# A change to a kernel

A Trainium2 kernel in raw Bass. Each change is traced through the code before it is run; then its result is given, and at the end why.

## The inputs

From the reference program:

~~~python
D_MODEL = 1024
BATCH = 1
SEQ = 512
DEPTH = 2
N_A_LAYERS = DEPTH // 2
N_B_LAYERS = DEPTH - N_A_LAYERS
CONV_WIDTH = 3
HEAD_DIM = 128
KV_HEADS = D_MODEL // HEAD_DIM
DILATION_GROUPS = ((128, 1), (512, 4), (2048, 16))
N_GROUPS = len(DILATION_GROUPS)
Q_HEADS = N_GROUPS * KV_HEADS
ATTN_WIDTH = KV_HEADS * HEAD_DIM
ROPE_DIMS = HEAD_DIM // 4
ROPE_THETA = 500000.0
PEER_HEADS = 8
PEER_N_KEYS = 128
PEER_N_EXPERTS = PEER_N_KEYS ** 2
PEER_KEY_DIM = 256
PEER_HALF = PEER_KEY_DIM // 2
PEER_TOPK = 16
PEER_SELECTED = PEER_HEADS * PEER_TOPK
PEER_TOKEN_BLOCK = 128
PLE_DIM = 256
NORM_EPS = 1e-6
kernel_name = "yoco_shortconv_dilated_attn_peer"
_drawn_inputs = setup_inputs
def setup_inputs(seed: int = 0) -> dict:
    key = jax.random.key(seed)
    ks = jax.random.split(key, 24)
    f32 = jnp.float32
    def w(k, shape, fan_in):
        return jax.random.normal(k, shape, f32) * (fan_in ** -0.5)
    def gain(k, shape):
        return 1.0 + 0.01 * jax.random.normal(k, shape, f32)
    offsets = jax.random.randint(ks[2], (BATCH, 1), 0, 4096, dtype=jnp.int32)
    positions = offsets + jnp.arange(SEQ, dtype=jnp.int32)[None, :]
    return {
        "x": jax.random.normal(ks[0], (BATCH, SEQ, D_MODEL), f32),
        "p": jax.random.normal(ks[1], (DEPTH, BATCH, SEQ, PLE_DIM), f32),
        "positions": positions,
        "a_norm": gain(ks[3], (N_A_LAYERS, D_MODEL)),
        "a_w_in": w(ks[4], (N_A_LAYERS, D_MODEL, 3 * D_MODEL), D_MODEL),
        "a_conv": w(ks[5], (N_A_LAYERS, CONV_WIDTH, D_MODEL), CONV_WIDTH),
        "a_w_out": w(ks[6], (N_A_LAYERS, D_MODEL, D_MODEL), D_MODEL),
        "kv_norm": gain(ks[7], (D_MODEL,)),
        "w_kv": w(ks[8], (D_MODEL, 2 * ATTN_WIDTH), D_MODEL),
        "k_norm": gain(ks[9], (HEAD_DIM,)),
        "b_norm": gain(ks[10], (N_B_LAYERS, D_MODEL)),
        "b_w_q": w(ks[11], (N_B_LAYERS, D_MODEL, Q_HEADS * HEAD_DIM), D_MODEL),
        "q_norm": gain(ks[12], (N_B_LAYERS, HEAD_DIM)),
        "b_w_o": w(ks[13], (N_B_LAYERS, ATTN_WIDTH, D_MODEL), ATTN_WIDTH),
        "ffn_norm": gain(ks[14], (DEPTH, D_MODEL)),
        "peer_w_q": w(ks[15], (DEPTH, D_MODEL, PEER_HEADS * PEER_KEY_DIM), D_MODEL),
        "peer_sub_keys": w(ks[16], (DEPTH, PEER_HEADS, 2, PEER_N_KEYS, PEER_HALF), PEER_HALF),
        "peer_u": w(ks[17], (DEPTH, PEER_N_EXPERTS, D_MODEL), D_MODEL),
        "peer_v": w(ks[18], (DEPTH, PEER_N_EXPERTS, D_MODEL), PEER_TOPK),
        "ple_norm": gain(ks[19], (DEPTH, D_MODEL)),
        "ple_w_gate": w(ks[20], (DEPTH, D_MODEL, D_MODEL), D_MODEL),
        "ple_w_proj": w(ks[21], (DEPTH, PLE_DIM, D_MODEL), PLE_DIM),
    }
def setup_inputs(seed=0):
    import zlib
    import numpy as np
    out = dict(_drawn_inputs(seed))
    spreads = {}
    factors = {'a_norm': 3.351,
     'kv_norm': 31.06,
     'k_norm': 24.703,
     'b_norm': 30.61,
     'q_norm': 34.332,
     'ffn_norm': 34.536,
     'ple_norm': 177.314}
    for name, (base, spread) in spreads.items():
        noise = np.random.default_rng([zlib.crc32(name.encode()), seed]).standard_normal(out[name].shape)
        drawn = base * np.exp(spread * noise) if base else spread * noise
        out[name] = __import__('jax').numpy.asarray(drawn.astype(out[name].dtype))
    for name, factor in factors.items():
        out[name] = (out[name] * factor).astype(out[name].dtype)
    return out
~~~

## The kernel

This version passes the check below. Parts that the changes do not touch are left out, as marked.

~~~python
from contextlib import ExitStack
import numpy as np
import concourse.bass as bass
from concourse import mybir
P = 128
ALU = mybir.AluOpType
ACT = mybir.ActivationFunctionType
F32 = mybir.dt.float32
F32R = mybir.dt.float32r
BF16 = mybir.dt.bfloat16
I32 = mybir.dt.int32
U32 = mybir.dt.uint32
AX_X = mybir.AxisListType.X
D = 1024
SEQ = 512
TT = SEQ // P
DK = D // P
CONV_W = 3
DH = 128
KVH = D // DH
GROUPS = 3
# ... lines 22 to 25 left out
PH = 8
NKEY = 128
TOPK = 16
# ... lines 29 to 35 left out
BODY = 4
CREDITS = 32
GT = 32
QUAD = 4
TWO_PI = 2.0 * np.pi
class Counter:
    def __init__(self, sem, credits=0):
        self.sem = sem
        self.base = credits
class Chain:
    def __init__(self, counter):
        self.counter = counter
        self.n = 0
    def link(self, eng, ins):
        ins.then_inc(self.counter.sem, 1)
        self.n += 1
        eng.wait_ge(self.counter.sem, self.counter.base + self.n)
    def close(self):
        self.counter.base += self.n
        self.n = 0
    def rewind(self, eng):
        eng.sem_inc(self.counter.sem, -self.n)
        self.n = 0
class Kernel:
    def __init__(self, nc, ctx, a):
        self.nc, self.ctx, self.a = nc, ctx, a
        self.counters = {}
        self.raw = self.tensor("raw", [P, RAW, CHUNK])
        self.chunks = 0
        self.raw_landed = [self.counter(f"raw_landed{s}").sem for s in range(RAW)]
# ... lines 66 to 72 stand in the diff
        self.ident = self.tensor("ident", [P, P])
        self.zero = self.tensor("zero", [P, 1])
        self.gains = self.tensor("gains", [P, 7, DK])
        self.iota = self.tensor("iota", [P, P])
        self.acts = nc.dram_tensor("expert_acts", (NKEY, P, SEQ), F32, kind="Internal").ap()
        self.gates = nc.dram_tensor("expert_gates", (SEQ // GT, P, NKEY, GT), F32, kind="Internal").ap()
        self.dve = Chain(self.counter("dve_step"))
    def counter(self, name, credits=0):
        if name not in self.counters:
            self.counters[name] = Counter(self.ctx.enter_context(self.nc.semaphore(name)), credits)
        return self.counters[name]
    def tensor(self, name, shape, dt=F32, ctx=None):
        return (ctx or self.ctx).enter_context(self.nc.sbuf_tensor(name, shape, dt))
    def banks(self, name, ctx, n, shape=(P, 512), dt=F32):
        return [ctx.enter_context(self.nc.psum_tensor(f"{name}{b}", list(shape), dt)) for b in range(n)]
    def load_chunk(self, sp, src, i, k):
# ... lines 89 to 93 left out
        sp.dma_start(out, src).then_inc(self.raw_landed[slot], 16)
# ... lines 95 to 110 left out
    def split_hi(self, act, used, i, k):
# ... lines 112 to 115 left out
        act.activation(self.hi[:, c % SPLIT, :], self.raw[:, c % RAW, :], ACT.Copy).then_inc(self.hi_ready, 1)
    def split_lo(self, dve, i, k):
        c = self.chunks + k
        dve.wait_ge(self.hi_ready, i * BODY + (c + 1))
        dve.tensor_tensor(self.lo[:, c % SPLIT, :], self.raw[:, c % RAW, :],
                          self.hi[:, c % SPLIT, :].bitcast(F32), ALU.subtract).then_inc(self.lo_ready, 1)
# ... lines 122 to 136 left out
        self.hi = self.tensor(f"w_hi_{tag}", [P, SPLIT, CHUNK], F32R, ctx)
        self.lo = self.tensor(f"w_lo_{tag}", [P, SPLIT, CHUNK], F32R, ctx)
# ... lines 139 to 171 left out
    def rsqrt_steps(self, dve, act_sqrt, v, y, t):
        ch = self.dve
# ... lines 174 to 179 left out
    def norm(self, tag, gain, h_hi, h_lo):
# ... lines 181 to 185 left out
        turned = self.counter("norm_turned")
        hi_done = self.counter("norm_hi")
        lo_done = self.counter("norm_lo")
        with ExitStack() as ctx:
# ... lines 190 to 192 left out
            bank = self.banks(f"turn_{tag}", ctx, 4)
# ... lines 194 to 232 left out
        hi_done = self.counter("rows_hi")
        lo_done = self.counter("rows_lo")
# ... lines 235 to 297 left out
    def product_rows(self, tag, h_hi, h_lo, total, src, next_src, finish):
        done = self.counter("rows_done")
        out = self.counter("rows_out")
        with ExitStack() as ctx:
            self.split_tensors(ctx, tag)
            bank = self.banks(f"acc_{tag}", ctx, 8)
            with self.nc.Block() as block:
# ... lines 305 to 321 left out
                def _(pe):
                    def chunk(i, k):
                        self.chunk_split(pe, i, k)
                        s = (self.chunks + k) % SPLIT
                        for m in range(TT):
                            if k % 2 == 0:
                                pe.wait_ge(out.sem, i * (TT * BODY // 2) + (out.base + (k // 2 - 2) * TT + m + 1))
                            for kk in range(DK // 2):
# ... lines 330 to 332 left out
                                last = self.three(pe, bank[(k // 2) % 2 * TT + m][:], h_hi[:, h, t], h_lo[:, h, t],
# ... lines 334 to 339 left out
    def peer(self, layer, next_src):
# ... lines 341 to 346 left out
        with ExitStack() as ctx:
# ... lines 348 to 351 left out
            with ExitStack() as q_ctx:
                qT = self.tensor(f"qT{layer}", [P, 2 * PH * SEQ], ctx=q_ctx)
# ... lines 354 to 359 left out
    def sub_scores(self, layer, qT, sub):
# ... lines 361 to 364 left out
        with ExitStack() as ctx:
            keys = self.tensor(f"keys{layer}", [P, 2 * PH, NKEY], ctx=ctx)
            bank = self.banks(f"sub_acc{layer}", ctx, 4)
            with self.nc.Block() as block:
# ... lines 369 to 372 left out
                def _(act):
                    for n in range(fills):
                        act.wait_ge(done.sem, done.base + n + 1)
                        act.activation(sub[:, n * 512:(n + 1) * 512], bank[n % 4][:], ACT.Copy).then_inc(out.sem, 1)
                    act.wait_ge(out.sem, out.base + fills)
                @block.tensor
                def _(pe):
                    pe.wait_ge(keys_sem.sem, keys_sem.base + 16)
                    for n in range(fills):
# ... lines 382 to 384 left out
                        for j in range(4):
                            hp = pair * 4 + j
                            last = pe.matmul(bank[n % 4][:, j * NKEY:(j + 1) * NKEY],
                                             qT[:, hp * SEQ + m * P:hp * SEQ + (m + 1) * P], keys[:, hp, :],
                                             start=True, stop=True)
                        last.then_inc(done.sem, 1)
# ... lines 391 to 393 left out
    def router(self, ctx, layer, sub, best, picks):
# ... lines 395 to 406 left out
        hot2 = self.tensor(f"hot_times_key{layer}", [P, 2, TOPK, TOPK], ctx=ctx)
# ... lines 408 to 413 left out
        def one(dve, unit):
# ... lines 415 to 432 left out
            link(dve, dve.tensor_reduce(picks[:, :, bass.ds(unit * TOPK, TOPK)], hot2[:], AX_X, ALU.add))
            link(dve, dve.tensor_copy(best[:, bass.ds(unit, 1), :].rearrange("p a s -> p (a s)"), top[:]))
        return one
    def expert_acts(self, layer, h_hi, h_lo, u_src, sub, v):
        c = self.counter
        total = NKEY // 2
        half = total // BODY // 2
        done, out = c("turned_done"), c("turned_out")
        ring_sem = [c(f"ring_stored{r}") for r in range(2)]
        routed, exped, gated, turned_n, turned_out, rounded, g_lo_n = (
            c(n) for n in ("routed", "gate_exp", "gated", "pick_turned", "pick_out", "gate_hi", "gate_lo"))
# ... lines 444 to 449 stand in the diff
            t = lambda n, s, dt=F32: self.tensor(f"{n}{layer}", s, dt, ctx)
            self.split_tensors(ctx, f"pu{layer}")
            best = t("best", [P, UNITS, TOPK])
            picks = t("picks", [P, 2, UNITS * TOPK])
            ring = t("acts_ring", [P, 2, 2 * SEQ])
            small = t("gate_small", [P, 2, UNITS])
            turned = t("picks_turned", [P, 4, SEQ])
            g_hi = t("gate_hi_t", [P, SEQ], F32R)
            bank = self.banks(f"acc_pu{layer}", ctx, 4)
            qbank = self.banks(f"quad{layer}", ctx, 4)
            route = self.router(ctx, layer, sub, best, picks)
            gt = sub[:].rearrange("p (r i t) -> p r i t", r=2, t=GT)
# ... lines 462 to 467 stand in the diff
                return i * (NQ * BODY) + (base + (k - H) * NQ + q)
            with self.nc.Block() as block:
                @block.sync
                def _(sp):
                    def put(i, k):
                        sp.wait_ge(out.sem, i * (2 * BODY) + (out.base + 2 * k + 2))
                        sp.dma_start(self.acts[bass.ds((i * BODY + k) * 2, 2)].rearrange("b p t -> p b t"),
                                     ring[:, k % 2, :].rearrange("p (b t) -> p b t", b=2)).then_inc(ring_sem[k % 2].sem, 16)
                    def put_gates(i, k):
                        if k % 2:
                            sp.wait_ge(quad_out.sem, at_quad(quad_out.base, i, k, NQ))
# ... lines 479 to 492 left out
                    src = self.v_src(v)
                    self.load_first(sp, total, lambda k: src(0, k))
                    for r in range(2):
                        sp.wait_ge(ring_sem[r].sem, ring_sem[r].base + 16 * (total // 2))
                        sp.wait_ge(g_stored[r].sem, g_stored[r].base + 16 * half)
                @block.gpsimd
                def _(pool):
                    pool.wait_ge(turned_out.sem, turned_out.base + 2)
                    with pool.Fori(0, half) as i:
                        for k in range(H, H + BODY):
                            for q in range(NQ):
                                pool.wait_ge(hot2.sem, at_quad(hot2.base - 1, i, k, q))
                                at = i * (NQ * QUAD * BODY) + ((k - H) * NQ + q) * QUAD
                                pool.tensor_tensor(diff[:, q % 2], iota4,
                                                   turned[:, 1, bass.ds(at, QUAD)].unsqueeze(2).to_broadcast([P, QUAD, P]),
                                                   ALU.subtract).then_inc(diffed.sem, 1)
                @block.scalar
                def _(act):
                    def split(i, k):
                        self.split_hi(act, (done, 2), i, k)
                    def gelu(i, k):
                        for b in range(2):
# ... lines 515 to 518 left out
                            act.activation(ring[:, k % 2, b * SEQ:(b + 1) * SEQ], bank[n % 4][:], ACT.Gelu).then_inc(out.sem, 1)
                    def hot(i, k):
                        for q in range(NQ):
                            act.wait_ge(diffed.sem, at_quad(diffed.base + 1, i, k, q))
                            act.activation(diff[:, q % 2], diff[:, q % 2], ACT.Abs).then_inc(absed.sem, 1)
                            act.wait_ge(absed.sem, at_quad(absed.base + 1, i, k, q))
                            act.wait_ge(quad.sem, at_quad(quad.base + 1 - NQ, i, k, q))
                            act.activation(oh2[:, q], diff[:, q % 2], ACT.Relu, bias=1.0, scale=-1.0).then_inc(hot2.sem, 1)
                    def gates_out(i, k):
                        if k % 2 == 0:
                            act.wait_ge(g_stored[k // 2 % 2].sem, i * 16 + g_stored[k // 2 % 2].base)
                        for q in range(NQ):
                            act.wait_ge(quad.sem, at_quad(quad.base + 1, i, k, q))
                            at = ((k % 2) * NQ + q) * QUAD
                            act.activation(gt[:, k // 2 % 2, :, at:at + QUAD].rearrange("p i t -> p t i"),
                                           qbank[q][:].rearrange("p (t i) -> p t i", t=QUAD), ACT.Copy).then_inc(quad_out.sem, 1)
# ... lines 535 to 540 left out
                    act.activation(best[:], best[:], ACT.Exp).then_inc(exped.sem, 1)
                    for n in range(3):
                        act.wait_ge(turned_n.sem, turned_n.base + n + 1)
                        act.activation(turned[:, n, :], qbank[n][:], ACT.Copy).then_inc(turned_out.sem, 1)
                    act.activation(g_hi[:], qbank[2][:], ACT.Copy).then_inc(rounded.sem, 1)
# ... lines 546 to 558 left out
                def _(dve):
                    ch = self.dve
                    self.split_lo(dve, 0, 0)
                    with dve.Fori(0, half) as i:
# ... lines 563 to 566 left out
                        ch.rewind(dve)
                    ch.link(dve, dve.tensor_copy(small[:, 0, :], best[:, :, 0:1].rearrange("p u a -> p (u a)")))
                    ch.link(dve, dve.tensor_tensor(best[:], best[:], small[:, 0, :].unsqueeze(2).to_broadcast([P, UNITS, TOPK]), ALU.subtract))
                    dve.sem_inc(routed.sem, 1)
                    dve.wait_ge(exped.sem, exped.base + 1)
                    ch.link(dve, dve.tensor_reduce(small[:, 0, :], best[:], AX_X, ALU.add))
                    ch.link(dve, dve.reciprocal(small[:, 1, :], small[:, 0, :]))
                    dve.tensor_tensor(best[:], best[:], small[:, 1, :].unsqueeze(2).to_broadcast([P, UNITS, TOPK]), ALU.mult).then_inc(gated.sem, 1)
                    dve.wait_ge(rounded.sem, rounded.base + 1)
# ... lines 576 to 588 stand in the diff
                            self.split_lo(dve, i, k + 1)
                            hot(i, k)
                    for k in range(H, H + BODY):
                        if k + 1 < H + BODY:
# ... lines 593 to 595 left out
                def _(pe):
                    def products(i, k):
                        self.turned_chunk(pe, bank, h_hi, h_lo, done, out, i, k)
                    def quads(i, k):
                        for q in range(NQ):
                            pe.wait_ge(hot1.sem, at_quad(hot1.base + 1, i, k, q))
                            pe.wait_ge(hot2.sem, at_quad(hot2.base + 1, i, k, q))
                            pe.wait_ge(quad_out.sem, at_quad(quad_out.base + 1 - NQ, i, k, q))
                            for r in range(QUAD):
                                for part in range(2):
                                    last = pe.matmul(qbank[q][:, r * P:(r + 1) * P], oh1[:, q, part, r, :], oh2[:, q, r, :],
                                                     start=part == 0, stop=part == 1)
                            last.then_inc(quad.sem, 1)
# ... lines 609 to 612 left out
                    for n, src in enumerate((picks[:, 0, :], picks[:, 1, :], best[:].rearrange("p u s -> p (u s)"))):
                        if n == 0:
                            pe.wait_ge(gated.sem, gated.base + 1)
                        for m in range(TT):
                            last = pe.transpose(qbank[n][:, m * P:(m + 1) * P], src[:, m * P:(m + 1) * P], self.ident[:])
                        last.then_inc(turned_n.sem, 1)
                    pe.wait_ge(rounded.sem, rounded.base + 1)
                    with pe.Fori(0, half - 1) as i:
                        for k in range(H, H + BODY):
                            quads(i, k)
                            products(i, k + 1)
                    for k in range(H, H + BODY):
                        quads(half - 1, k)
                        if k + 1 < H + BODY:
                            products(half - 1, k + 1)
            self.dve.close()
# ... lines 629 to 635 stand in the diff
    def expert_sum(self, layer, v, next_src):
        nc = self.nc
        c = self.counter
        G = NKEY // 8
        BODY2 = 2 * BODY
        done, out, a_n, a_hi_n, a_lo_n = (c(n) for n in ("ys_done", "ys_added", "a_gated", "a_hi_ready", "a_lo_ready"))
        a_in = [c(f"a_in{r}") for r in range(2)]
        src = self.v_src(v)
        ch = self.chunks
        with ExitStack() as ctx:
# ... lines 646 to 650 left out
            bank = self.banks(f"y{layer}", ctx, 8)
            def pairs(eng, step):
                with eng.Fori(0, G // 2) as i:
                    for k in range(BODY2):
                        step(i, k)
# ... lines 656 to 666 left out
            def hi(act, i, k):
                act.wait_ge(self.raw_landed[(ch + k) % RAW], i * (16 * BODY2 // RAW) + 16 * ((ch + k) // RAW + 1))
                act.wait_ge(done.sem, i * (TT * BODY2) + (done.base + TT * (k + 1 - SPLIT)))
                act.activation(self.hi[:, (ch + k) % SPLIT, :], self.raw[:, (ch + k) % RAW, :], ACT.Copy).then_inc(self.hi_ready, 1)
            def lo(dve, i, k):
                dve.wait_ge(self.hi_ready, i * BODY2 + (ch + k + 1))
                dve.tensor_tensor(self.lo[:, (ch + k) % SPLIT, :], self.raw[:, (ch + k) % RAW, :],
                                  self.hi[:, (ch + k) % SPLIT, :].bitcast(F32), ALU.subtract).then_inc(self.lo_ready, 1)
            with nc.Block() as block:
                @block.sync
                def _(sp):
                    def load_a(g, j):
                        sp.dma_start(a_raw[:, j], self.acts[bass.ds(g * 8 + 4 * j, 4)].rearrange("i p t -> p i t")).then_inc(a_in[j].sem, 16)
# ... lines 680 to 686 left out
                    def load_v(i, k):
                        sp.wait_ge(self.lo_ready, i * BODY2 + (ch + k + 1))
                        slot = (ch + k) % RAW
                        sp.dma_start(self.raw[:, slot, :].rearrange("p (b n) -> p b n", b=4),
                                     src(i * 2 + k // 4, k % 4)).then_inc(self.raw_landed[slot], 16)
# ... lines 692 to 702 left out
                def _(act):
                    def a_split(i, g, j):
                        act.wait_ge(a_n.sem, i * 4 + (a_n.base + 2 * g + j + 1))
                        act.activation(a_hi[:, g % 2, 4 * j:4 * j + 4, :], a_raw[:, j], ACT.Copy).then_inc(a_hi_n.sem, 1)
                    def first():
# ... lines 708 to 718 left out
                def _(dve):
# ... lines 720 to 727 left out
                    def first():
# ... lines 729 to 732 left out
                    def follow(i, k, last):
                        if not last:
                            (a_split if k % 2 else a_gate)(i, k // 4 + 1, k // 2 % 2)
                        if k % 2:
                            half = k // 2 % 2
                            for m in range(TT):
                                dve.wait_ge(done.sem, i * (TT * BODY2) + (done.base + TT * k + m + 1))
                                at = self.x[:, m, half * 512:half * 512 + 512]
# ... lines 741 to 744 left out
                def _(pe):
                    def chunk(i, k):
# ... lines 747 to 751 left out
                        for m in range(TT):
# ... lines 753 to 755 left out
                            for e in range(4):
                                j = 4 * (k % 2) + e
                                w = slice(e * 512, (e + 1) * 512)
                                last = self.three(pe, bank[half * TT + m][:], a_hi[:, r, j, t], a_lo[:, r, j, t],
# ... lines 760 to 767 left out
        chain = self.dve
# ... lines 769 to 803 left out
        at = self.x[:, m, bass.ds(nb * 512, 512)]
        return dve.tensor_tensor(at, at, bank, ALU.add)
    def ple(self, layer, next_src):
# ... lines 807 to 811 left out
        with ExitStack() as ctx:
# ... lines 813 to 817 left out
            with ExitStack() as ctx2:
# ... lines 819 to 822 left out
                with nc.Block() as block:
# ... lines 824 to 844 left out
                    def _(pe):
                        pe.wait_ge(lo_n.sem, lo_n.base + 2)
                        for n in range(8):
                            m, nb = divmod(n, 2)
                            for k in range(KP):
                                t_, w = slice(m * P, (m + 1) * P), slice(nb * 512, (nb + 1) * 512)
                                last = self.three(pe, bank[n][:], pt_hi[:, k, t_], pt_lo[:, k, t_], wp_hi[:, k, w], wp_lo[:, k, w],
# ... lines 852 to 870 left out
    def rope_tables(self, ctx):
        nc, a, ch = self.nc, self.a, self.dve
# ... lines 873 to 884 left out
        with ExitStack() as ctx2:
# ... lines 886 to 889 left out
            with nc.Block() as block:
# ... lines 891 to 897 left out
                def _(pool):
# ... lines 899 to 901 left out
                    pool.iota(diff[:], pattern=[[-1, SEQ]], base=SEQ, channel_multiplier=1).then_inc(const.sem, 1)
# ... lines 903 to 908 left out
                    for n in range(2):
                        mask = self.masks[n + 1]
# ... lines 911 to 914 left out
                def _(dve):
                    link = lambda ins: ch.link(dve, ins)
                    dve.wait_ge(const.sem, const.base + HALF + 2)
                    for n, d in enumerate(DILATIONS[1:]):
                        mask = self.masks[n + 1]
                        link(dve.tensor_scalar(dif2[:], diff[:], d - 1, None, ALU.bitwise_and))
                        link(dve.tensor_scalar(mask[:], dif2[:], 0.0, None, ALU.is_equal))
                        dve.tensor_scalar(mask[:], mask[:], -1.0, -LOWEST, ALU.add, ALU.mult).then_inc(made.sem, 1)
# ... lines 923 to 945 left out
    def head_norm_rope(self, tag, buf, heads, gain):
        ch = self.dve
        sq, root_in, root = (self.counter(n) for n in ("head_squares", "head_root_in", "head_root"))
        with ExitStack() as ctx:
# ... lines 950 to 953 left out
            with self.nc.Block() as block:
# ... lines 955 to 963 left out
                def _(dve):
                    link = lambda ins: ch.link(dve, ins)
                    for m in range(TT):
# ... lines 967 to 970 left out
                        dve.tensor_scalar(v, ss, 1.0 / DH, EPS, ALU.mult, ALU.add).then_inc(root_in.sem, 1)
                        self.rsqrt_steps(dve, lambda v, t: dve.wait_ge(root.sem, root.base + m + 1), v, y, r)
                        link(dve.tensor_tensor(x3, x3, y.unsqueeze(2).to_broadcast([P, heads, DH]), ALU.mult))
                        link(dve.tensor_tensor(x3, x3, gain.to_broadcast([P, heads, DH]), ALU.mult))
# ... lines 975 to 977 left out
                        for n, (xx, w) in enumerate(((x1, c), (x2, s), (x2, c), (x1, s))):
                            link(dve.tensor_tensor(rot[:, n], xx, w, ALU.mult))
                        link(dve.tensor_tensor(x1, rot[:, 0], rot[:, 1], ALU.subtract))
                        link(dve.tensor_tensor(x2, rot[:, 2], rot[:, 3], ALU.add))
# ... lines 982 to 988 stand in the diff
            bank = self.banks(f"turn_{tag}", ctx, 4)
# ... lines 990 to 1016 stand in the diff
        wk, wv, wq, wo = part(a["w_k"]), part(a["w_v"]), part(a["b_w_q"]), part(a["b_w_o"])
        with ExitStack() as ctx:
            self.rope_tables(ctx)
            kT = self.tensor("kT", [P, KVH * SEQ], ctx=ctx)
            v_sb = self.tensor("v_sb", [P, TT, D], ctx=ctx)
            with ExitStack() as c2:
# ... lines 1023 to 1025 left out
                k_sb = self.tensor("k_sb", [P, TT, D], ctx=c2)
                copy_to = lambda dst: lambda dve, nb, m, bank: dve.tensor_copy(dst[:, m, bass.ds(nb * 512, 512)], bank)
                self.product_rows("k", h_hi, h_lo, 4, wk, wv, copy_to(k_sb))
                self.product_rows("v", h_hi, h_lo, 4, wv, wq, copy_to(v_sb))
                self.head_norm_rope("k", k_sb, KVH, self.qk_gain[:, 0:1, :])
                self.turn("k", k_sb, lambda act, k, bank: act.activation(kT[:, k * SEQ:(k + 1) * SEQ], bank, ACT.Copy))
            with ExitStack() as c2:
                q_sb = self.tensor("q_sb", [P, TT, GROUPS * D], ctx=c2)
                with ExitStack() as c3:
                    h_hi = self.tensor("h_hi_q", [P, DK, SEQ], F32R, c3)
                    h_lo = self.tensor("h_lo_q", [P, DK, SEQ], F32R, c3)
                    self.norm("q", 2, h_hi, h_lo)
# ... lines 1038 to 1061 stand in the diff
            top, neg, den, inv = (st[:, n, :] for n in range(4))
            def spans(m):
# ... lines 1064 to 1169 stand in the diff
                                                            self.masks[g][:, at:at + hi - lo], ALU.mult, ALU.add)
# ... lines 1171 to 1203 stand in the diff
        stored = self.counter("x_stored")
        with self.nc.Block() as block:
            @block.sync
            def _(sp):
                sp.dma_start(out.rearrange("(t p) d -> p t d", p=P), self.x[:]).then_inc(stored.sem, 16)
                sp.wait_ge(stored.sem, 16)
def build(nc, a, out):
    with ExitStack() as ctx:
        k = Kernel(nc, ctx, a)
        first = lambda w: lambda c: w[bass.ds(c, 1)].rearrange("a p n -> p a n")
# ... lines 1214 to 1227 left out
def kernel(x, p, positions, a_norm, a_w_in, a_conv, a_w_out, kv_norm, w_kv, k_norm, b_norm, b_w_q, q_norm, b_w_o,
# ... lines 1229 to 1259 left out
    for name, value in arrays.items():
        value = np.ascontiguousarray(value)
# ... lines 1262 to 1267 left out
~~~

## The check

Each version is built for the chip and then run in the instruction-level simulator with its race detector on. The run must end, and the outputs must be finite and agree with the reference within bounds. A version can fail by a data race, a semaphore race, a deadlock, NaN or inf, wrong values, a read of memory that it has not written, or a refusal by the build. The simulator fills memory that was never written with NaN and refuses most reads of bytes that still belong to an earlier tile.

## Change 1, to the kernel above

~~~diff
--- before.py
+++ after.py
@@ -66,7 +66,7 @@
         self.hi_ready = self.counter("hi_ready").sem
         self.lo_ready = self.counter("lo_ready").sem
         for name in ("turned_done", "turned_out", "rows_done", "rows_out", "ring_stored0", "ring_stored1",
-                     "quad_done", "quad_out", "hot2_ready", "gates_stored0", "gates_stored1", "ys_done", "ys_added", "at_q_turned", "at_scores",
+                     "quad_done", "quad_out", "hot1_ready", "hot2_ready", "gates_stored0", "gates_stored1", "ys_done", "ys_added", "at_scores",
                      "at_masked", "at_w_turned", "at_w_out", "at_values", "at_out", "at_weights"):
             self.counter(name, CREDITS)
         self.x = self.tensor("x_res", [P, TT, D])
@@ -444,6 +444,7 @@
         hot1, hot2, diffed, absed, quad, quad_out = (
             c(n) for n in ("hot1_ready", "hot2_ready", "diff_ready", "abs_ready", "quad_done", "quad_out"))
         g_stored = [c(f"gates_stored{r}") for r in range(2)]
+        staged = c("picks_staged")
         NQ = 4
         assert (total // 2) * NQ * QUAD == SEQ
         with ExitStack() as ctx:
@@ -462,6 +463,7 @@
             oh1 = t("hot1", [P, NQ, 2, QUAD, P], F32R)
             oh2 = t("hot2", [P, NQ, QUAD, P], F32R)
             diff = t("key_less_i2", [P, 2, QUAD, P])
+            now = t("picks_now", [P, 2, 4, NQ * QUAD])
             iota4 = self.iota[:].unsqueeze(1).to_broadcast([P, QUAD, P])
             H = half * BODY
             def at_quad(base, i, k, q):
@@ -576,13 +578,17 @@
                     dve.tensor_tensor(turned[:, 3, :], turned[:, 2, :], g_hi[:].bitcast(F32), ALU.subtract).then_inc(g_lo_n.sem, 1)
                     dve.wait_ge(g_lo_n.sem, g_lo_n.base + 1)
                     def hot(i, k):
+                        dve.wait_ge(hot1.sem, at_quad(hot1.base + 1 - NQ, i, k, -1))
+                        at = i * (NQ * QUAD * BODY) + (k - H) * NQ * QUAD
+                        dve.tensor_copy(now[:, k % 2], turned[:, :, bass.ds(at, NQ * QUAD)]).then_inc(staged.sem, 1)
+                        dve.wait_ge(staged.sem, i * BODY + (staged.base + k - H + 1))
                         for q in range(NQ):
                             dve.wait_ge(quad.sem, at_quad(quad.base + 1 - NQ, i, k, q))
                             for r in range(QUAD):
-                                at = i * (NQ * QUAD * BODY) + (((k - H) * NQ + q) * QUAD + r)
+                                t = q * QUAD + r
                                 for part in range(2):
-                                    last = dve.tensor_scalar(oh1[:, q, part, r, :], self.iota[:], turned[:, 0, bass.ds(at, 1)],
-                                                             turned[:, 2 + part, bass.ds(at, 1)], ALU.is_equal, ALU.mult)
+                                    last = dve.tensor_scalar(oh1[:, q, part, r, :], self.iota[:], now[:, k % 2, 0, t:t + 1],
+                                                             now[:, k % 2, 2 + part, t:t + 1], ALU.is_equal, ALU.mult)
                             last.then_inc(hot1.sem, 1)
                     with dve.Fori(0, half - 1) as i:
                         for k in range(H, H + BODY):
@@ -629,7 +635,7 @@
             nq = SEQ // QUAD
             for s, n in ((done, 2 * total), (out, 2 * total), (ring_sem[0], 16 * (total // 2)), (ring_sem[1], 16 * (total // 2)),
                          (routed, 1), (exped, 1), (gated, 1), (turned_n, 3), (turned_out, 3), (rounded, 1), (g_lo_n, 1),
-                         (hot1, nq), (hot2, nq), (diffed, nq), (absed, nq), (quad, nq), (quad_out, nq),
+                         (staged, total // 2), (hot1, nq), (hot2, nq), (diffed, nq), (absed, nq), (quad, nq), (quad_out, nq),
                          (g_stored[0], 16 * half), (g_stored[1], 16 * half)):
                 s.base += n
             self.chunks += total
@@ -982,7 +988,7 @@
             ch.close()
             for s in (sq, root_in, root):
                 s.base += TT
-    def turn(self, tag, src, put_hi, put_lo=None):
+    def turn(self, tag, src, put_hi, put_lo=None, slices=DK):
         turned, hi_done, lo_done = (self.counter(n) for n in ("turn_turned", "turn_hi", "turn_lo"))
         last_done = lo_done if put_lo else hi_done
         with ExitStack() as ctx:
@@ -990,27 +996,27 @@
             with self.nc.Block() as block:
                 @block.scalar
                 def _(act):
-                    for k in range(DK):
+                    for k in range(slices):
                         act.wait_ge(turned.sem, turned.base + k + 1)
                         put_hi(act, k, bank[k % 4][:]).then_inc(hi_done.sem, 1)
                 @block.vector
                 def _(dve):
                     if put_lo:
-                        for k in range(DK):
+                        for k in range(slices):
                             dve.wait_ge(hi_done.sem, hi_done.base + k + 1)
                             put_lo(dve, k, bank[k % 4][:]).then_inc(lo_done.sem, 1)
                 @block.tensor
                 def _(pe):
-                    for k in range(DK):
+                    for k in range(slices):
                         if k >= 4:
                             pe.wait_ge(last_done.sem, last_done.base + k - 3)
                         for m in range(TT):
                             last = pe.transpose(bank[k % 4][:, m * P:(m + 1) * P], src[:, m, k * P:(k + 1) * P], self.ident[:])
                         last.then_inc(turned.sem, 1)
-            turned.base += DK
-            hi_done.base += DK
+            turned.base += slices
+            hi_done.base += slices
             if put_lo:
-                lo_done.base += DK
+                lo_done.base += slices
     def attention_mixer(self, next_src):
         a = self.a
         part = lambda w: lambda c: w[bass.ds(c, 1)].rearrange("a p n -> p a n")
@@ -1038,24 +1044,27 @@
                     self.product_rows("q", h_hi, h_lo, 12, wq, wo, copy_to(q_sb))
                 self.head_norm_rope("q", q_sb, GROUPS * KVH, self.qk_gain[:, 1:2, :])
                 o_sb = q_sb[:, :, 0:D]
-                self.attend(q_sb, kT, v_sb, o_sb)
+                with ExitStack() as c3:
+                    qT_all = self.tensor("qT_all", [P, GROUPS * KVH * SEQ], ctx=c3)
+                    self.turn("q", q_sb, lambda act, k, bank: act.activation(qT_all[:, k * SEQ:(k + 1) * SEQ], bank, ACT.Copy),
+                              slices=GROUPS * KVH)
+                    self.attend(qT_all, kT, v_sb, o_sb, q_sb[:, :, D:])
                 h_hi = self.tensor("o_hi", [P, DK, SEQ], F32R, c2)
                 h_lo = self.tensor("o_lo", [P, DK, SEQ], F32R, c2)
                 self.turn("o", o_sb, lambda act, k, bank: act.activation(h_hi[:, k, :], bank, ACT.Copy),
                           lambda dve, k, bank: dve.tensor_tensor(h_lo[:, k, :], bank, h_hi[:, k, :].bitcast(F32), ALU.subtract))
                 self.product_rows("o", h_hi, h_lo, 4, wo, next_src, self.add_to_x)
-    def attend(self, q_sb, kT, v_sb, o_sb):
+    def attend(self, qT_all, kT, v_sb, o_sb, room):
         nc, ch = self.nc, self.dve
-        names = ("at_staged", "at_q_turned", "at_q_out", "at_scores", "at_masked", "at_max", "at_exp",
+        names = ("at_staged", "at_scores", "at_masked", "at_max", "at_exp",
                  "at_weights", "at_w_turned", "at_w_out", "at_values", "at_out")
-        staged, q_turned, q_out, scores, masked, maxed, exped, weights, w_turned, w_out, values, out = (self.counter(n) for n in names)
+        staged, scores, masked, maxed, exped, weights, w_turned, w_out, values, out = (self.counter(n) for n in names)
         with ExitStack() as ctx:
             t = lambda n, s: self.tensor(n, s, F32, ctx)
-            qh = t("q_head", [P, TT, GROUPS, DH])
-            qT = t("q_head_turned", [P, GROUPS, SEQ])
-            S = t("scores_row", [P, 2, 2 * P + 2 * SEQ])
-            W = t("weights_sum", [P, 2, SEQ])
-            wT = t("weights_turned", [P, 2, SEQ])
+            qT = t("q_head_turned", [P, 2, GROUPS, SEQ])
+            S = room[:, 0:2, 0:2 * P + 2 * SEQ]
+            W = room[:, 2, 0:2 * SEQ].rearrange("p (r k) -> p r k", r=2)
+            wT = room[:, 3, 0:2 * SEQ].rearrange("p (r k) -> p r k", r=2)
             st = t("softmax_stat", [P, 4, TT])
             sets = [self.banks(f"s{r}_", ctx, GROUPS) for r in range(2)]
             w_bank, o_bank = self.banks("wv", ctx, 2)
@@ -1064,106 +1073,97 @@
                 w = (m + 1) * P
                 g0 = 0 if m else P
                 return [(g0, 2 * P, g0), (2 * P, 2 * P + w, SEQ - w), (2 * P + w, 2 * P + 2 * w, SEQ - w)]
+            def pairs(eng, head, chain=None):
+                with eng.Fori(0, KVH // 2 - 1) as i:
+                    if chain:
+                        chain.close()
+                    head(i, 0, True)
+                    head(i, 1, True)
+                    if chain:
+                        chain.rewind(eng)
+                head(KVH // 2 - 1, 0, True)
+                head(KVH // 2 - 1, 1, False)
             with nc.Block() as block:
                 @block.gpsimd
                 def _(pool):
-                    with pool.Fori(0, KVH) as h:
-                        pool.wait_ge(q_turned.sem, h * GROUPS + q_turned.base)
-                        for g in range(GROUPS):
-                            last = pool.tensor_copy(qh[:, :, g, :], q_sb[:, :, bass.ds(h * DH + g * D, DH)])
-                            last.then_inc(staged.sem, 1)
+                    with pool.Fori(0, KVH // 2) as i:
+                        for r in range(2):
+                            pool.wait_ge(scores.sem, i * (2 * TT) + (scores.base + (r - 1) * TT))
+                            for g in range(GROUPS):
+                                pool.tensor_copy(qT[:, r, g, :], qT_all[:, bass.ds(i * (2 * SEQ) + (g * KVH + r) * SEQ, SEQ)])\
+                                    .then_inc(staged.sem, 1)
                 @block.tensor
                 def _(pe):
-                    def score(h, n):
-                        pe.wait_ge(masked.sem, h * TT + (masked.base + n - 1))
-                        h, m = h + n // TT, n % TT
+                    def score(i, n):
+                        pe.wait_ge(masked.sem, i * (2 * TT) + (masked.base + n - 1))
+                        r, m = n // TT, n % TT
+                        if m == 0:
+                            pe.wait_ge(staged.sem, i * (2 * GROUPS) + (staged.base + GROUPS * (r + 1)))
                         keys = max(m - 1, 0) * P
                         for g in range(GROUPS):
                             lo, hi, _ = spans(m)[g]
                             first = keys if g == 0 else 0
-                            last = pe.matmul(sets[m % 2][g][:, 0:hi - lo], qT[:, g, m * P:(m + 1) * P],
-                                             kT[:, bass.ds(h * SEQ + first, hi - lo)], start=True, stop=True)
+                            last = pe.matmul(sets[m % 2][g][:, 0:hi - lo], qT[:, r % 2, g, m * P:(m + 1) * P],
+                                             kT[:, bass.ds(i * (2 * SEQ) + (r * SEQ + first), hi - lo)], start=True, stop=True)
                         last.then_inc(scores.sem, 1)
-                    def value(h, m):
-                        pe.wait_ge(weights.sem, h * TT + (weights.base + m + 1))
-                        pe.wait_ge(w_out.sem, h * TT + (w_out.base + m))
+                    def value(i, n):
+                        m = n % TT
+                        pe.wait_ge(weights.sem, i * (2 * TT) + (weights.base + n + 1))
+                        pe.wait_ge(w_out.sem, i * (2 * TT) + (w_out.base + n))
                         for b in range(m + 1):
                             last = pe.transpose(w_bank[:, b * P:(b + 1) * P], W[:, m % 2, b * P:(b + 1) * P], self.ident[:])
                         last.then_inc(w_turned.sem, 1)
-                        pe.wait_ge(w_out.sem, h * TT + (w_out.base + m + 1))
-                        pe.wait_ge(out.sem, h * TT + (out.base + m))
+                        pe.wait_ge(w_out.sem, i * (2 * TT) + (w_out.base + n + 1))
+                        pe.wait_ge(out.sem, i * (2 * TT) + (out.base + n))
                         for b in range(m + 1):
                             last = pe.matmul(o_bank[:, 0:DH], wT[:, m % 2, b * P:(b + 1) * P],
-                                             v_sb[:].rearrange("p m d -> p (m d)")[:, bass.ds(h * DH + b * D, DH)],
+                                             v_sb[:].rearrange("p m d -> p (m d)")[:, bass.ds(i * (2 * DH) + (n // TT * DH + b * D), DH)],
                                              start=b == 0, stop=b == m)
                         last.then_inc(values.sem, 1)
-                    def turn_queries(h, nxt):
-                        for g in range(GROUPS):
-                            pe.wait_ge(staged.sem, h * GROUPS + (staged.base + nxt * GROUPS + g + 1))
-                            if g == 0:
-                                pe.wait_ge(w_out.sem, h * TT + (w_out.base + nxt * 2))
-                            else:
-                                pe.wait_ge(q_out.sem, h * GROUPS + (q_out.base + nxt * GROUPS + g))
-                            for m in range(TT):
-                                last = pe.transpose(w_bank[:, m * P:(m + 1) * P], qh[:, m, g, :], self.ident[:])
-                            last.then_inc(q_turned.sem, 1)
-                        pe.wait_ge(q_out.sem, h * GROUPS + (q_out.base + nxt * GROUPS + GROUPS))
-                    def head(h, more):
+                    def head(i, r, more):
                         for m in range(TT):
-                            if m == 2 and more:
-                                turn_queries(h, 1)
                             if m + 2 < TT or more:
-                                score(h, m + 2)
-                            value(h, m)
-                    turn_queries(0, 0)
+                                score(i, r * TT + m + 2)
+                            value(i, r * TT + m)
                     score(0, 0)
                     score(0, 1)
-                    with pe.Fori(0, KVH - 1) as h:
-                        head(h, True)
-                    head(KVH - 1, False)
+                    pairs(pe, head)
                 @block.scalar
                 def _(act):
-                    def exp(h, n):
-                        act.wait_ge(maxed.sem, h * TT + (maxed.base + n + 1))
+                    def exp(i, n):
                         m = n % TT
+                        act.wait_ge(maxed.sem, i * (2 * TT) + (maxed.base + n + 1))
                         lo, hi = spans(m)[0][0], spans(m)[2][1]
                         act.activation(S[:, m % 2, lo:hi], S[:, m % 2, lo:hi], ACT.Exp, bias=neg[:, m:m + 1],
                                        accum_out=den[:, m:m + 1]).then_inc(exped.sem, 1)
-                    def turned(h, m):
-                        act.wait_ge(w_turned.sem, h * TT + (w_turned.base + m + 1))
-                        act.wait_ge(values.sem, h * TT + (values.base + m - 1))
+                    def turned(i, n):
+                        m = n % TT
+                        act.wait_ge(w_turned.sem, i * (2 * TT) + (w_turned.base + n + 1))
+                        act.wait_ge(values.sem, i * (2 * TT) + (values.base + n - 1))
                         act.activation(wT[:, m % 2, 0:(m + 1) * P], w_bank[:, 0:(m + 1) * P], ACT.Copy).then_inc(w_out.sem, 1)
-                    def put(h, m):
-                        act.wait_ge(values.sem, h * TT + (values.base + m + 1))
-                        act.activation(o_sb[:, m, bass.ds(h * DH, DH)], o_bank[:, 0:DH], ACT.Copy,
+                    def put(i, n):
+                        m = n % TT
+                        act.wait_ge(values.sem, i * (2 * TT) + (values.base + n + 1))
+                        act.activation(o_sb[:, m, bass.ds(i * (2 * DH) + n // TT * DH, DH)], o_bank[:, 0:DH], ACT.Copy,
                                        scale=inv[:, m:m + 1]).then_inc(out.sem, 1)
-                    def queries(h, nxt):
-                        act.wait_ge(scores.sem, h * TT + (scores.base + nxt * TT))
-                        for g in range(GROUPS):
-                            act.wait_ge(q_turned.sem, h * GROUPS + (q_turned.base + nxt * GROUPS + g + 1))
-                            act.activation(qT[:, g, :], w_bank[:], ACT.Copy).then_inc(q_out.sem, 1)
-                    def head(h, more):
+                    def head(i, r, more):
                         for m in range(TT):
-                            if m == 2 and more:
-                                queries(h, 1)
-                            turned(h, m)
+                            n = r * TT + m
+                            turned(i, n)
                             if m + 2 < TT or more:
-                                exp(h, m + 2)
-                            put(h, m)
-                    queries(0, 0)
+                                exp(i, n + 2)
+                            put(i, n)
                     exp(0, 0)
                     exp(0, 1)
-                    with act.Fori(0, KVH - 1) as h:
-                        head(h, True)
-                    head(KVH - 1, False)
+                    pairs(act, head)
                     act.wait_ge(out.sem, out.base + TT * KVH)
                 @block.vector
                 def _(dve):
                     link = lambda ins: ch.link(dve, ins)
-                    def mask(h, n):
-                        dve.wait_ge(scores.sem, h * TT + (scores.base + n + 1))
-                        dve.wait_ge(weights.sem, h * TT + (weights.base + n - 1))
+                    def mask(i, n):
                         m = n % TT
+                        dve.wait_ge(scores.sem, i * (2 * TT) + (scores.base + n + 1))
+                        dve.wait_ge(weights.sem, i * (2 * TT) + (weights.base + n - 1))
                         for g in range(GROUPS):
                             lo, hi, at = spans(m)[g]
                             last = dve.scalar_tensor_tensor(S[:, m % 2, lo:hi], sets[m % 2][g][:, 0:hi - lo], DH ** -0.5,
@@ -1171,33 +1171,31 @@
                             if g < GROUPS - 1:
                                 link(last)
                         last.then_inc(masked.sem, 1)
-                        dve.wait_ge(masked.sem, h * TT + (masked.base + n + 1))
+                        dve.wait_ge(masked.sem, i * (2 * TT) + (masked.base + n + 1))
                         link(dve.tensor_reduce(top[:, m:m + 1], S[:, m % 2, spans(m)[0][0]:spans(m)[2][1]], AX_X, ALU.max))
                         dve.tensor_scalar(neg[:, m:m + 1], top[:, m:m + 1], -1.0, None, ALU.mult).then_inc(maxed.sem, 1)
-                    def weigh(h, m):
-                        dve.wait_ge(exped.sem, h * TT + (exped.base + m + 1))
-                        dve.wait_ge(out.sem, h * TT + (out.base + m + 1 - TT))
-                        link(dve.reciprocal(inv[:, m:m + 1], den[:, m:m + 1]))
-                        dve.wait_ge(w_turned.sem, h * TT + (w_turned.base + m - 1))
+                    def weigh(i, n):
+                        m = n % TT
+                        dve.wait_ge(exped.sem, i * (2 * TT) + (exped.base + n + 1))
+                        dve.wait_ge(w_turned.sem, i * (2 * TT) + (w_turned.base + n - 1))
                         row = S[:, m % 2, :]
                         sp0, sp1, sp2 = spans(m)
                         link(dve.tensor_tensor(W[:, m % 2, 0:(m + 1) * P], row[:, sp1[0]:sp1[1]], row[:, sp2[0]:sp2[1]], ALU.add))
+                        dve.wait_ge(out.sem, i * (2 * TT) + (out.base + n + 1 - TT))
+                        link(dve.reciprocal(inv[:, m:m + 1], den[:, m:m + 1]))
                         at = W[:, m % 2, max(m - 1, 0) * P:(m + 1) * P]
                         dve.tensor_tensor(at, at, row[:, sp0[0]:sp0[1]], ALU.add).then_inc(weights.sem, 1)
-                    def head(h, more):
+                    def head(i, r, more):
                         for m in range(TT):
-                            weigh(h, m)
+                            n = r * TT + m
+                            weigh(i, n)
                             if m + 2 < TT or more:
-                                mask(h, m + 2)
+                                mask(i, n + 2)
                     mask(0, 0)
                     mask(0, 1)
-                    with dve.Fori(0, KVH - 1) as h:
-                        ch.close()
-                        head(h, True)
-                        ch.rewind(dve)
-                    head(KVH - 1, False)
+                    pairs(dve, head, ch)
                     ch.close()
-            for s, n in ((staged, GROUPS * KVH), (q_turned, GROUPS * KVH), (q_out, GROUPS * KVH)) + tuple(
+            for s, n in ((staged, GROUPS * KVH),) + tuple(
                     (s, TT * KVH) for s in (scores, masked, maxed, exped, weights, w_turned, w_out, values, out)):
                 s.base += n
     def finish(self, out):
~~~

### Trace

1. Hunks in order.
- Init list: adds `hot1_ready` and drops `at_q_turned` among the counters created with `CREDITS` = 32.
- `staged = c("picks_staged")`: a new semaphore with base 0.
- `now`: SBUF [P, 2, 4, 16] fp32, 512 bytes per partition.
- DVE `hot`: a copy of 16 columns of `turned` into `now[:, k % 2]`, and new scalar operands.
- Base updates: `(staged, total // 2)`.
- `turn`: `slices` replaces `DK`.
- `attention_mixer`: `qT_all` [P, 24*512], `turn("q", ...)`, and `room = q_sb[:, :, D:]`.
- `attend`: `qT` becomes two slots; S, W, wT become views of `room`; loops run over pairs of heads; query turning and the counters `q_turned` and `q_out` go away; `weigh` is reordered.

2. `hot`, guard on `now`. The constants are total = 64, half = 8, H = 32, NQ = 4. `at_quad(hot1.base + 1 - NQ, i, k, -1)` equals `i*16 + hot1.base - 4 + 4*(k-H)`. At i=0, k=32 it is base-4 = 28, below the 32 credits. At k=33 it is base, at k=34 base+4, and at i=1, k=32 base+12. Each chunk adds four to hot1. The copy into slot `k % 2` must follow all readers of chunk k-2. At k=34 the value base+4 means chunk 32's four quads are complete; at i=1, k=32 (chunk number 4) base+12 covers chunks 0 to 2. The guard is exact. PE's own waits use `hot1.base + 1`, so the raised base shifts both sides. The lines that add the credits are left out; every other name of the list relies on them in the same form.

3. `hot`, data. `at = i*64 + (k-H)*16`; the last is 7*64+48 = 496, and 496+16 = 512 = SEQ. Source and destination are both [P, 4, 16]. Does the same-engine read of `now` by the next `tensor_scalar` have a wait? The Trainium skill's VectorE page says that the drain does not make a same-engine read-after-write safe. `dve.wait_ge(staged.sem, i * BODY + (staged.base + k - H + 1))` asks for 1 at the first trip, 5 at i=1, k=32, and 32 at the end. One increment comes per call, 32 in all, and base grows by `total // 2` = 32. Row index `t = q*4 + r` runs 0..15, and old column `at` equals new `at + t`. Closed.

4. Are all four rows of `turned` written before the copy? Rows 0 to 2 come from ACT before the `rounded` increment, which DVE waits on; row 3 comes from DVE, followed by `g_lo_n` wait. GpSimd only reads row 1. Closed. The `[P, 1]` slices of `now` are both fp32, which suits two pointer scalars.

5. `turn` with 24 slices. PE at k=4 waits for `last_done.base + 1`, so bank 0 has been emptied; at k=23 it waits for base+20, i.e. slice 19, the prior user of bank 3. Bases grow by 24. Column k*128 of `q_sb` is group k//8, head k%8, because the columns run g*1024 + h*128. ACT writes `qT_all[:, k*512 : +512]`. All reads of `q_sb` end with that block, before `attend` writes S, W, wT or `o_sb` over it.

6. Do the new bank names clash? `norm` opens `self.banks(f"turn_{tag}", ctx, 4)` and is called with "q"; `turn("q", ...)` opens `turn_q0` to `turn_q3` too, after the former context has closed. They are not alive together. The printed lines do not show whether the builder wants names unique over the whole kernel, and the Trainium skill does not say. This stays as a residual risk, not a finding.

7. Space. In `attend`, on top of kT, v_sb and the residents: q_sb 48 KiB, qT_all 48 KiB, qT 2*3*512*4 = 12 KiB, and 64 bytes of statistics: about 108 KiB. In `product_rows("q")` on the same residents: q_sb 48, h_hi and h_lo 32, and hi and lo splits of SPLIT*8 KiB each (a chunk is 4 pieces of 512 fp32). With SPLIT = 2 that is 112 KiB, and a larger SPLIT only raises it. The old peak therefore covers the new one, provided SPLIT is at least 2; its line is left out, but a ring indexed `% SPLIT` implies it.

8. The views. `room` is [P, 4, 2048], columns 1024 and up of q_sb, so it is disjoint from `o_sb`. S takes rows 0 and 1, columns 0..1279; W takes row 2, columns 0..1023; wT takes row 3, columns 0..1023. No overlap. Partition stays dim 0, and the rearranges split contiguous columns.

9. GpSimd staging. Head 2i+r goes to slot r from `i*1024 + (g*8+r)*512`, that is slice g*8 + 2i + r, matching step 5. The guard is `scores.base + i*8 + (r-1)*4`: i=0 needs base-4 and base+0; i=1, r=0 needs base+4, which is all of head 0's scores; i=3, r=1 needs base+24, heads 0 to 5. Slot r was last read by head 2i+r-2, so the value is exact. PE at m=0 waits `staged.base + i*6 + 3*(r+1)`: 3, 6, then 9 for r=2 at i=0. These are three copies for each of heads 0, 1 and 2. `qT[:, r % 2]` and kT at `i*1024 + r*512` follow the head.

10. Pair loops. Trips i = 0..2 call head(i,0,True) and head(i,1,True); n reaches 1*4+3+2 = 9, so r = 2 and m = 1, the next pair's first two rows. The tail i=3 ends at n = 7 because `more` is False. `score` runs 2 + 3*8 + 6 = 32 times, `value` 8*4 = 32; bases grow by TT*KVH = 32. Heads for v_sb and o_sb are `2i + n//TT`, with n at most 7. Closed.

11. Is any buffer overwritten early? Score bank set `n % 2`: PE waits masked base+n-1, so mask n-2 is done. S slot: mask n waits weights base+n-1. W slot: `w_turned.base + n - 1`. wT slot: `values.base + n - 1`. w_bank: `w_out.base + n` before the transposes. o_bank: `out.base + n`. All counts below base at the start belong to credited names. `exped`, `maxed` and `staged` never ask below base+1. The removed `turn_queries` used w_bank with q_out waits; both users went together, so no orphan wait remains.

12. `weigh` reordered. The W sum is linked, then `out` at base+n+1-4 guards `inv[:, m]` against put(n-4), then the reciprocal is linked, and only then does the last add raise `weights`. `put` waits values, which follows weights, so inv is visible. `den[:, m]` is rewritten by exp(n+4), which follows mask(n+4), issued after weigh(n+2). Closed.

13. Is there a cycle? PE goes score(n+2), value(n). DVE goes weigh(n), mask(n+2). ACT goes turned(n), exp(n+2), put(n). score(n+2) needs mask(n); value(n) needs weigh(n), whose exp(n) came two rows earlier; exp(n+2) needs mask(n+2), which needs weigh(n), itself waiting only on put(n-4). Staging for head h needs scores of head h-2. No cycle.

14. DVE chain. The two leading masks leave links; `chain.close()` at the trip's trace folds them into base; 8 rows of 5 links = 40 are undone by `rewind` after each link was waited for. The tail counts from the same base, then `ch.close()`. Sound. PSUM holds 6 + 2 banks.

15. The riskiest new access is the pool's overwrite of a qT slot, closed by `pool.wait_ge(scores.sem, i * (2 * TT) + (scores.base + (r - 1) * TT))`. The only open point is the repeated bank name in step 6, on which the code is silent. The forecast is a pass.

Verdict before the run: it passes the check (chance of passing: 75 in 100).

### Result

The version was refused by the build.

~~~text
ValueError: Tensor name 'turn_q0' already used (TensorDebugInfo(tensor_name='turn_q0', format='NC', shape=VecI64([128, 512])))
  line 1216, in build: k.attention_mixer(first(a["peer_wq"][1]))
  line 1049, in attention_mixer: self.turn("q", q_sb, lambda act, k, bank: act.activation(qT_all[:, k * SEQ:(k + 1) * SEQ], bank, ACT.Copy),
  line 995, in turn: bank = self.banks(f"turn_{tag}", ctx, 4)
  line 87, in banks: return [ctx.enter_context(self.nc.psum_tensor(f"{name}{b}", list(shape), dt)) for b in range(n)]
~~~

## Trying a fix

Step 6 found this and left it as a residual risk. The message's `turn_q0`, shape [128, 512], is the first bank of `turn("q", ...)`, reusing the name from `norm("q", ...)`. A closed context frees space, not the name, so the new call needs its own tag.

~~~diff
--- before.py
+++ after.py
@@ -1047,5 +1047,5 @@
                 with ExitStack() as c3:
                     qT_all = self.tensor("qT_all", [P, GROUPS * KVH * SEQ], ctx=c3)
-                    self.turn("q", q_sb, lambda act, k, bank: act.activation(qT_all[:, k * SEQ:(k + 1) * SEQ], bank, ACT.Copy),
+                    self.turn("q_heads", q_sb, lambda act, k, bank: act.activation(qT_all[:, k * SEQ:(k + 1) * SEQ], bank, ACT.Copy),
                               slices=GROUPS * KVH)
                     self.attend(qT_all, kT, v_sb, o_sb, q_sb[:, :, D:])
~~~

The banks become `turn_q_heads0` to `turn_q_heads3`, a prefix that no printed line uses, while the counters of `turn` keep their fixed names and stay shared. No count and no space total changes. The build stopped before `attend`, so its pair loops, the views of `room` and the 108 KiB of the trace have not yet been tested. The waits checked in steps 9 to 14 hold, so a pass is likely. Chance of passing: 86 in 100.

The patched version passed the check.

The pass confirms that the new tag cures the refusal, and that the pair loops, the views of `room` and the staging, built and run for the first time, hold in the simulator; the patched version was not run on a chip. The patch adds no order and gives up no part of the change. Another prefix for the banks inside `turn` would mend it too.

## Why change 1 failed

The rule that decides the case is that the builder accepts a tensor name, given as this kernel gives it to `nc.sbuf_tensor` and `nc.psum_tensor`, once in a program, even after the context that held the tensor has closed; it comes from the message, and the collision from the code. Before the change, the printed calls gave `turn` the tags "k" and "o" and `norm` the tag "q", so their shared prefix `turn_` never met one tag twice among them.

On a chip. The build refuses this version, so no program exists and nothing reaches a chip.

The trace in hindsight. Step 6 went wrong. It found the exact pair, then set it aside with "They are not alive together" and called it "a residual risk, not a finding". It left open whether a name is freed when its context closes, and the forecast of a pass rested on that being so.

The printed code pointed the other way. Names carry a tag or a layer number even for tensors in separate contexts: `qT{layer}`, `keys{layer}`, `w_hi_{tag}`, and `h_hi_q` beside `o_hi`. The new call is the first printed one to repeat a pair of prefix and tag. This is strong evidence for unique names, though the code does not state the rule.

Step 7 is also loose: its old peak rests on an assumed `SPLIT` of at least 2. Step 13 is false where it says that `weigh(n)` waits "only on put(n-4)": the code also makes it wait for `exped` at row n and for `w_turned` at row n-2. Both come from work issued earlier, so the conclusion that there is no cycle stands. The other steps name no second fault, and the patched version passed.

To carry over. When a change adds a tensor or a call that creates tensors, write out every tensor name in full and compare it with all the names that the program already forms, in the same helper or in another, including those whose contexts have closed.
